# A change to a kernel

A Trainium2 kernel in Tile. Each change is traced through the code before it is run; then its result is given, and at the end why.

## The inputs

From the reference program:

~~~python
D_MODEL = 1024
BATCH = 1
SEQ = 1024
DEPTH = 1
MEM_LEN = 256
NORM_EPS = 1e-6
HALF_STEP = 0.5
D_FF = 2816
RWKV_HEADS = 8
RWKV_HEAD_DIM = 64
RWKV_WIDTH = RWKV_HEADS * RWKV_HEAD_DIM
DECAY_LORA = 64
AAA_LORA = 64
GATE_LORA = 128
RWKV_GN_EPS = 64e-5
RWKV_SIZES = (RWKV_WIDTH, RWKV_WIDTH, RWKV_WIDTH, DECAY_LORA, AAA_LORA, GATE_LORA)
RWKV_COLS = 3 * RWKV_WIDTH + DECAY_LORA + AAA_LORA + GATE_LORA
SWA_Q_HEADS = 8
SWA_KV_HEADS = 2
SWA_GROUP = SWA_Q_HEADS // SWA_KV_HEADS
SWA_HEAD_DIM = 64
SWA_SIZES = (SWA_Q_HEADS * SWA_HEAD_DIM, SWA_KV_HEADS * SWA_HEAD_DIM, SWA_KV_HEADS * SWA_HEAD_DIM)
SWA_COLS = SWA_Q_HEADS * SWA_HEAD_DIM + 2 * SWA_KV_HEADS * SWA_HEAD_DIM
WINDOW = 128
BLOCK = 128
ROPE_THETA = 500000.0
ROPE_DIM = SWA_HEAD_DIM // 4
MEM_HEADS = 4
MEM_HEAD_DIM = 128
MEM_WIDTH = MEM_HEADS * MEM_HEAD_DIM
N_BRANCH = 3
BRANCH_WIDTH = 512
IN_SIZES = (RWKV_COLS, SWA_COLS, MEM_WIDTH, N_BRANCH * D_MODEL)
NEG_INF = -1e30
~~~

The reference program's inputs, by name, type and shape:

~~~text
x: float32 [1, 1024, 1024]
mem: float32 [1, 256, 1024]
positions: int32 [1, 1024]
ffn1_pre_g: float32 [1, 1024]
ffn1_w_in: float32 [1, 1024, 5632]
ffn1_w_out: float32 [1, 2816, 1024]
ffn1_post_g: float32 [1, 1024]
mix_pre_g: float32 [1, 1024]
w_in: float32 [1, 1024, 6144]
gate_b: float32 [1, 3072]
rwkv_mu: float32 [1, 1792]
rwkv_w0: float32 [1, 512]
rwkv_w_up: float32 [1, 64, 512]
rwkv_a0: float32 [1, 512]
rwkv_a_up: float32 [1, 64, 512]
rwkv_g_up: float32 [1, 128, 512]
rwkv_k_k: float32 [1, 512]
rwkv_k_a: float32 [1, 512]
rwkv_r_k: float32 [1, 8, 64]
rwkv_gn_g: float32 [1, 512]
rwkv_gn_b: float32 [1, 512]
swa_sinks: float32 [1, 8]
mem_norm_g: float32 [1, 1024]
mem_w_kv: float32 [1, 1024, 1024]
w_branch: float32 [1, 3, 512, 1024]
w_out: float32 [1, 1024, 1024]
mix_post_g: float32 [1, 1024]
ffn2_pre_g: float32 [1, 1024]
ffn2_w_in: float32 [1, 1024, 5632]
ffn2_w_out: float32 [1, 2816, 1024]
ffn2_post_g: float32 [1, 1024]
~~~

## The kernel

This version passes the check below. Parts that the changes do not touch are left out, as marked.

~~~python
import contextlib
import numpy as np
import concourse.bacc as bacc
import concourse.bass as bass
import concourse.tile as tile
from concourse import mybir
from concourse.bass_utils import run_bass_kernel_spmd
F32 = mybir.dt.float32
F32R = mybir.dt.float32r
I32 = mybir.dt.int32
ALU = mybir.AluOpType
ACT = mybir.ActivationFunctionType
AXX = mybir.AxisListType.X
P = 128
T = 1024
TH = 512
D = 1024
KD = D // P
DFF = 2816
KF = DFF // P
MEM = 256
EPS = 1e-6
KO = KF // 2
OUT_PHASES = {"ffn1": ("a11", "s1", "s2", "s3", "s4", "a22", "a12"), "ffn2": ("a11", "s1", "s2", "s4", "s3", "a12", "a22")}
OUT_FACTOR = {"a11": "b11", "s1": "t1", "s2": "t2", "s4": "b22", "s3": "t3", "a12": "b21", "a22": "t4"}
FACTORS = ("b11", "t1", "t2", "b22", "t3", "b21", "t4")
OUT_BLOCKS = {"a11": (0,), "s1": (1, 2), "s2": (0,), "s3": (0, 1), "s4": (3,), "a22": (2,), "a12": (3,)}
OUT_AHEAD = 12
FOURTH = 4
OUT_RAWS = {"ffn1": 2, "ffn2": 4}
FIRST = {"ffn1": 16, "ffn2": 14}
UNSCALED = 8
WARM = 14
MIX_FIRST = (12, 13, 8, 4)
FILL = (18, 19, 14, 15)
HALVES = ((0, 0, TH), (1, 0, TH))
TAIL = ((0, 0, TH // 2), (0, TH // 2, TH))
NPAIR = 4
MAIN_PSUM = ("po", "px", "py", "pr", "pgate", "pq", "pb", "pw")
OPS = 8
KEEP = KO - OPS
RAWS = 4
KH = KD // 2
BRANCHES = (0, 2, 1)
ATT_BLOCKS = (18, 19, 14, 15, 16, 17, 20, 21, 22, 23)
GATES_EARLY = 13
GATES_FIRST = 8
GATES_MEM = 6
ATT_ROW = {f: i for i, f in enumerate(ATT_BLOCKS)}
NEG = -1e30
C = 64
NC_ = T // C
DECAY = float(np.exp(-0.5))
GN_EPS = 64e-5
THETA = 500000.0
def _two_pi_parts():
    rest, parts = 2.0 * np.pi, []
    for _ in range(2):
        parts.append(float(np.ldexp(np.floor(np.ldexp(rest, 8 + 11 * len(parts))), -8 - 11 * len(parts))))
        rest -= parts[-1]
    return parts + [float(np.float32(rest))]
TWO_PI_PARTS = _two_pi_parts()
VECS = [
# ... lines 64 to 68 left out
VOFF = {}
# ... lines 70 to 73 left out
NVEC = _o
class Builder:
    def __init__(self, nc, tc, io):
        self.nc, self.tc, self.io = nc, tc, io
# ... lines 78 to 118 left out
    def raw_half(self, stage):
        pool, tag, bufs = {None: (self.wpool, "w_raw", RAWS), "in": (self.stage_pool, "t", 8), "out": (self.stage_pool, "w_raw2", self.out_raws)}[stage]
        return pool.tile([P, TH], F32, tag=tag, name="w_raw", bufs=bufs).rearrange("p (k c) -> p k c", c=P)
    def raw(self):
        used = self.raw_pos - len(self.raw_ready)
        while self.raw_pos < min(used + RAWS, len(self.raws)):
            src, stage = self.raws[self.raw_pos]
            if stage not in (None, self.stage):
                break
            t = self.raw_half(stage)
            self.nc.sync.dma_start(t, src)
            self.raw_ready.append(t)
            self.raw_pos += 1
            self.raw_then.get(self.raw_pos, lambda: None)()
        return self.raw_ready.pop(0)
    def operand(self, x, engine=None, pool=None):
        bufs = KEEP if pool else OPS
        pool = pool or self.wpool
        hi = pool.tile([P, 4, P], F32R, tag="w_hi", name="w_hi", bufs=bufs)
        self.nc.scalar.copy(hi, x)
        lo = pool.tile([P, 4, P], F32R, tag="w_lo", name="w_lo", bufs=bufs)
        (engine or self.nc.vector).tensor_tensor(lo, x, hi.bitcast(F32), ALU.subtract)
        return hi, lo
    def operands(self):
        V, G = self.nc.vector, self.nc.gpsimd
        for name, i in self.seq:
# ... lines 145 to 158 left out
            if kind in ("rest", "pair"):
                b1, b2 = self.raw(), self.raw()
                s = self.wpool.tile([P, 4, P], F32, tag="w_sum", name="w_sum", bufs=1)
# ... lines 162 to 170 left out
    def out_operand(self, name, ph, i):
        V = self.nc.vector
# ... lines 173 to 175 left out
        if ph == "s1":
# ... lines 177 to 179 left out
            s = self.qpool.tile([P, TH], F32, tag=tag, name="w_sum", bufs=bufs).rearrange("p (k c) -> p k c", c=P)
# ... lines 181 to 192 left out
    def prefetch(self):
        with self.tc.high_priority(offset=self.lead):
            while self.op_pos < self.op_base + OPS:
                o = next(self.gen, None)
                if o is None:
                    return
                self.ops_ready.append(o)
                self.op_pos += 1
    def take(self, name, i, hold=False):
        if not hold:
            self.op_base = self.op_use
        self.prefetch()
        key, op = self.ops_ready.pop(0)
        assert key == (name, i), (key, name, i)
        self.op_use += 1
        return op
    def strip(self, name, i, hold=False):
        a = self.take(name, i, hold)
        return a, self.take(name, i, True)
    @staticmethod
    def block(w, k):
        return tuple(t[:, k % 4] for t in w[k // 4])
    def vec(self, name, j=0):
        o, n = VOFF[name]
        return self.vecs[:, o + j : o + j + 1]
    def mm3(self, out, w, x, first, last, **kw):
        (wh, wl), (xh, xl) = w, x
        mm = self.nc.tensor.matmul
        mm(out, wh, xh, start=first, stop=False, **kw)
        mm(out, wh, xl, start=False, stop=False, **kw)
        mm(out, wl, xh, start=False, stop=last, **kw)
    def project(self, w, u, outs):
        for k in range(KD):
            for h, o in outs.items():
                self.mm3(o, self.block(w, k), u[k][h], k == 0, k == KD - 1)
    def product(self, ps, w, x, first=False, last=False):
        for k in range(KH):
            self.mm3(ps, tuple(t[:, k] for t in w), x[k], first and k == 0, last and k == KH - 1, skip_group_check=True)
    def psum(self, name="mm", tag=None):
        tag = tag or ("mm" if name in MAIN_PSUM else "bg")
        return self.pmm.tile([P, TH], F32, tag=tag, name=name, bufs=4)
    def rstd(self, sqs, width, pool, n=TH, columns=False, quick=False, between=None, tag=None):
        nc = self.nc
        V = nc.vector
# ... lines 237 to 243 left out
        m, y, hm, q = (pool.tile([P, 4], F32, tag="rs" + t, name="rs" + t, bufs=2)[:, :nb] for t in "myhq")
# ... lines 245 to 266 left out
    def split(self, x, hi, lo):
        self.nc.scalar.copy(hi, x)
        self.nc.vector.tensor_tensor(lo, x, hi.bitcast(F32), ALU.subtract)
    def sum_squares(self, xs, pool):
        nc = self.nc
        n = xs[0].shape[1]
        acc = None
        for x in xs:
            sq = pool.tile([P, n], F32, tag=f"sq{n}", name="sq", bufs=3)
            nc.scalar.activation(sq, x, ACT.Square)
            if acc is None:
                acc = sq
            else:
                nc.vector.tensor_tensor(acc, acc, sq, ALU.add)
        return acc
    def pre_norm(self, x, part, gname, u, pool, tag=None, between=None):
        h, lo, hi = part
        xs = [t[h][:, lo:hi] for t in x]
        rs = self.rstd([self.sum_squares(xs, pool)], D, pool, hi - lo, tag=tag, between=between)[:, : hi - lo]
        for k in range(KD):
            if lo == 0:
                u[k][h] = self.u_tile(), self.u_tile()
            t = pool.tile([P, TH], F32, tag="un", name="un", bufs=2)[:, : hi - lo]
            self.nc.vector.scalar_tensor_tensor(t, xs[k], self.vec(gname, k), rs, ALU.mult, ALU.mult)
            self.split(t, *(y[:, lo:hi] for y in u[k][h]))
    def u_tile(self, dtype=F32R):
        return self.upool.tile([P, TH], dtype, tag="u", name="u")
    def acc_tiles(self):
        out = self.new_u()
        for h in (0, 1):
            for k in range(KD):
                out[k][h] = self.qpool.tile([P, TH], F32, tag="acc", name="acc", bufs=16)
        return out
    def project_first(self, u, h, raw, f):
        w, o = self.strip("win", f), self.psum("pr")
        self.project(w, u, {h: o})
        self.nc.scalar.copy(raw[:, 8 + h * TH : 8 + (h + 1) * TH], o)
    def factors_norm(self, xs, part, gname, pool, rs=None):
        h, lo, hi = part
        xs = [x[h][:, lo:hi] for x in xs]
        if rs is None:
            rs = self.rstd([self.sum_squares(xs, pool)], D, pool, hi - lo)[:, : hi - lo]
        for k in (0, 4, 1, 5, 2, 6, 3, 7):
            self.nc.vector.scalar_tensor_tensor(xs[k], xs[k], self.vec(gname, k), rs, ALU.mult, ALU.mult)
    def factors_first(self, xs):
        self.fs = {"b11": [], "b21": []}
        for k in range(KD):
            if k < KH:
                hi, lo = self.u_tile(), self.u_tile()
            else:
                hi, lo = (self.qpool.tile([P, TH], F32R, tag="r2", name="r2", bufs=8) for _ in (0, 1))
            self.split(xs[k][0], hi, lo)
            self.fs["b11" if k < KH else "b21"].append((hi, lo))
    def factors_begin(self, pool):
        fs = self.fs
        for n in ("t2", "b22", "t1"):
            fs[n] = [(self.u_tile(), self.u_tile()) for _ in range(KH)]
        self.t3, self.t2 = ([pool.tile([P, TH], F32, tag="t", name="t", bufs=8) for _ in range(KH)] for _ in (0, 1))
    def quarters(self, xs):
        return ([xs[k + a][h] for k in range(KH)] for h in (0, 1) for a in (0, KH))
    def factors_part(self, xs, part, pool):
        V = self.nc.vector
# ... lines 329 to 335 left out
        for k in range(KH):
            t1 = pool.tile([P, TH], F32, tag="up" if k < 2 else "m1", name="t1", bufs=2)
            V.tensor_tensor(*cut(t1, x12[k], x11[k]), ALU.subtract)
            self.split(*cut(t1, *fs["t1"][k]))
    def factors_end(self, xs):
        V = self.nc.vector
        fs = self.fs
        x11, x21, x12, x22 = self.quarters(xs)
        quarter = lambda: self.qpool.tile([P, TH], F32R, tag="acc", name="f", bufs=16)
        for k in range(KH):
            V.tensor_tensor(self.t2[k], x21[k], self.t2[k], ALU.subtract)
        fs["t3"] = [(quarter(), quarter()) for _ in range(KH)]
        fs["t4"] = [(quarter(), quarter()) for _ in range(KH)]
        for x, n in ((self.t3, "t3"), (x22, "b22"), (self.t2, "t4")):
            for k in range(KH):
                self.split(x[k], *fs[n][k])
    def unscaled_gates(self, f, x, pool, first_d):
# ... lines 353 to 355 left out
        def split(ks):
            for k in ks:
                hi, lo = raw[k]
                g = self.vec(f + "_pre_g", k)
                nc.scalar.activation(hi, x[k][0], ACT.Copy, scale=g)
                V.scalar_tensor_tensor(lo, x[k][0], g, hi.bitcast(F32), ALU.mult, ALU.subtract)
        def scale(t, ps):
            with self.tc.high_priority(offset=self.urgent):
                V.tensor_tensor(t, ps, rs, ALU.mult)
        m_tile = lambda: pool.tile([P, TH], F32, tag="t", name="m1", bufs=8)
        pair = lambda j, evict=None, between=None: self.gate_pair(f, j, lower, upper, pool, m_tile, evict, between)
        def scaled(j):
            for i, (m, g) in enumerate(pair(j, scale)):
                self.store_first(first_d, j + i, m, g, g)
# ... lines 370 to 387 left out
    def gate_pair(self, f, j, lower, upper, pool, m_tile, evict=None, between=None, silu=False):
        def copy(t, ps, func=ACT.Copy):
            with self.tc.high_priority(offset=self.urgent):
                self.nc.scalar.activation(t, ps, func)
# ... lines 392 to 400 left out
        for i, ps in enumerate(pss):
            self.product(ps, self.take(f + "_upper", j + i), upper, last=True)
            gs.append(pool.tile([P, TH], F32, tag="gate", name="g", bufs=5))
            copy(gs[-1], ps, ACT.Silu) if silu else (evict or copy)(gs[-1], ps)
        return list(zip(ms, gs))
    def store_first(self, first_d, j, m, g, x=None):
        if x is not None:
            self.nc.scalar.activation(g, x, ACT.Silu)
        self.nc.gpsimd.dma_start(first_d[j, 0], m)
        self.nc.gpsimd.dma_start(first_d[j, 1], g)
    def gates_ahead(self, f, j, pool, first_d):
        px = lambda: pool.tile([P, TH], F32, tag="px", name="m1", bufs=3)
        for i, (m, g) in enumerate(self.gate_pair(f, j, self.fs["b11"], self.fs["b21"], pool, px, silu=True)):
            self.store_first(first_d, j + i, m, g)
    def ffn_in(self, f, x, fact_d, first_d, parts, norm, pre=None):
        nc, V = self.nc, self.nc.vector
        with self.tc.tile_pool(reuse_waits="tile", name="ffn_in", bufs=2) as pool:
# ... lines 418 to 430 left out
    def ffn_in_gate(self, name, j, pool):
        nc, fs = self.nc, self.fs
        px, py = self.psum("px"), self.psum("py")
        self.product(px, self.take(name, j), fs["b11"], True)
        x = pool.tile([P, TH], F32, tag="px", name="m1", bufs=3)
        with self.tc.high_priority(offset=self.urgent):
            nc.scalar.copy(x, px)
        self.product(py, self.take(name, j), fs["b21"], True, True)
        g = pool.tile([P, TH], F32, tag="gate", name="g", bufs=5)
# ... lines 440 to 443 left out
    def ffn_in_pair(self, f, j, pool, fact_d, first_d):
        nc, fs = self.nc, self.fs
        V = nc.vector
        ahead = j < FIRST[f]
        name = f + ("_rest" if ahead else "_pair")
        if ahead:
            px = self.psum("px")
            m1 = pool.tile([P, TH], F32, tag="m1", name="m1", bufs=2)
            g0 = pool.tile([P, TH], F32, tag="gate", name="g", bufs=5)
            nc.sync.dma_start(m1, first_d[j, 0])
            nc.sync.dma_start(g0, first_d[j, 1])
            with self.tc.high_priority(offset=self.lead):
                nc.scalar.copy(px, m1)
        else:
            px, _, g0 = self.ffn_in_gate(name, j, pool)
        def out(ps, what):
            t = pool.tile([P, TH], F32, tag="px", name=what, bufs=3)
            with self.tc.high_priority(offset=self.lead):
                nc.scalar.copy(t, ps)
            return t
        pz = self.psum("pz")
# ... lines 465 to 469 left out
        up = pool.tile([P, TH], F32, tag="up", name="up", bufs=2)
# ... lines 471 to 473 left out
        g1 = pool.tile([P, TH], F32, tag="gate", name="g", bufs=5)
# ... lines 475 to 478 left out
        temp = lambda n: pool.tile([P, TH], F32, tag="t", name=n, bufs=8)
# ... lines 480 to 501 left out
    def out_hidden(self, f, fact_d):
        for ph in OUT_PHASES[f]:
            for i in range(KO):
                x = self.qpool.tile([P, TH], F32, tag="hid", name="hid", bufs=3)
                self.nc.sync.dma_start(x, fact_d[FACTORS.index(OUT_FACTOR[ph]), i])
                hi, lo = self.u_tile(), self.u_tile()
                self.split(x, hi, lo)
                yield hi, lo
    def out_next(self):
        with self.tc.high_priority(offset=self.lead):
            while len(self.hid_ready) <= OUT_AHEAD:
                x = next(self.hid_gen, None)
                if x is None:
                    break
                self.hid_ready.append(x)
        return self.hid_ready.pop(0)
    def out_step(self, ps, w, x, first, last, cols=slice(0, TH), ms=range(4)):
        for m in ms:
            self.mm3(ps[m][:, cols], tuple(t[:, m] for t in w), tuple(t[:, cols] for t in x), first, last, skip_group_check=True)
    def out_evict(self, ph, ps, acc, cols=slice(0, TH)):
        o, h = {"a11": (0, 0), "a12": (0, 0), "s2": (0, 1), "s4": (0, 1), "s1": (4, 1), "s3": (4, 1), "a22": (4, 0)}[ph]
        for m in range(4):
            if h not in acc[o + m]:
                acc[o + m][h] = self.qpool.tile([P, TH], F32, tag="acc", name="acc", bufs=16)
            out, p = acc[o + m][h][:, cols], ps[m][:, cols]
            with self.tc.high_priority(offset=self.urgent if ph == "s2" else self.lead):
                if ph in ("a11", "s1", "s2", "a22"):
                    self.nc.scalar.copy(out, p)
                else:
                    self.nc.vector.tensor_tensor(out, p, out, ALU.add)
# ... lines 532 to 538 left out
        def operands(ph, i, keep):
            if keep and i < len(kept):
                return kept[i]
            x = self.take(f + "_out", (ph, i)), self.out_next()
            if keep:
                kept.append(x)
            return x
        def steps(ph, a, b, part=None, keep=False):
            cols = slice(*part[1:]) if part else slice(0, TH)
            if a == 0 and ph == phases[0]:
                a = FOURTH
                first = [operands(ph, i, keep) for i in range(a)]
                for ms in (range(3), (3,)):
                    for i in range(a):
                        self.out_step(banks[ph], *first[i], i == 0, False, cols, ms)
            for i in range(a, b):
                w, x = operands(ph, i, keep)
                self.out_step(banks[ph], w, x, i == 0 and ph in ("s1", "a12"), i == KO - 1 and ph in ("s4", "a22", "a12"), cols)
        def begin(ph):
            if ph in ("a11", "s1", "a12"):
                banks[ph] = [self.psum("po" if ph == "a11" else "pu") for _ in range(4)]
            else:
                banks[ph] = banks["s1" if ph == "s4" else "a11"]
        def phase(ph):
            begin(ph)
            steps(ph, 0, KO)
            self.out_evict(ph, banks[ph], acc)
# ... lines 566 to 600 left out
    def residual(self, res, part, tile):
        h, lo, hi = part
        xr = []
        for k in range(KD):
            t = tile()[:, lo:hi]
            self.nc.sync.dma_start(t, res[:, k, h * TH + lo : h * TH + hi])
            xr.append(t)
        return xr
    def res_tile(self):
        return self.qpool.tile([P, TH], F32, tag="r2", name="x_re", bufs=8)
    def post_norm(self, acc, part, gcol, xr, pool, save=None, tag=None, sq=None, banks=(), between=None):
# ... lines 612 to 616 left out
        with self.tc.high_priority(offset=self.urgent if end else 0):
            sq = sq or self.sum_squares(xs, pool)
            for k in banks:
                x, xs[k] = xs[k], self.qpool.tile([P, TH], F32, tag="acc", name="acc", bufs=16)[:, lo:hi]
                nc.scalar.copy(xs[k], x)
        rs = self.rstd([sq], D, pool, hi - lo, quick=end, between=self.between if end else between, tag=tag)[:, : hi - lo]
        for k in range(KD):
# ... lines 624 to 629 left out
    def new_u(self):
        return [{} for _ in range(KD)]
    def mixer_consts(self, cp):
        nc, io = self.nc, self.io
        V = nc.vector
        self.lora = cp.tile([P, 512], F32, name="lora")
        nc.scalar.dma_start(self.lora, io["lora"])
        self.g_up = cp.tile([P, 512], F32, name="g_up")
        nc.scalar.dma_start(self.g_up, io["g_up"])
        self.center = cp.tile([P, C], F32, name="center")
        for q in (0, 64):
            V.tensor_scalar(self.center[q : q + 64], self.ident[q : q + 64, q : q + 64], 1.0 / C, None, ALU.subtract)
        self.bones = cp.tile([P, P], F32, name="bones")
        V.memset(self.bones, 0.0)
        for q in (0, 64):
            V.memset(self.bones[q : q + 64, q : q + 64], 1.0)
        self.gmask = cp.tile([P, 2, C], F32, name="gmask")
# ... lines 647 to 651 left out
        self.neg_kk = cp.tile([P, NPAIR], F32, name="neg_kk")
        o = VOFF["rwkv_k_k"][0]
        V.tensor_scalar(self.neg_kk, self.vecs[:, o : o + 4], -1.0, None, ALU.mult)
        self.half_ka, self.half_w0, self.half_a0 = (cp.tile([P, NPAIR], F32, name="half_" + n) for n in ("ka", "w0", "a0"))
# ... lines 656 to 658 left out
        self.one_ka = cp.tile([P, NPAIR], F32, name="one_ka")
        V.tensor_scalar(self.one_ka, self.half_ka, -1.0, 1.0, ALU.mult, ALU.add)
        self.half_gb = cp.tile([P, 24], F32, name="half_gb")
        o = VOFF["gate_b"][0]
        V.tensor_scalar(self.half_gb, self.vecs[:, o : o + 24], 0.5, None, ALU.mult)
        self.ln_half = cp.tile([P, 1], F32, name="ln_half")
        V.memset(self.ln_half, float(np.log(0.5)))
        self.sinks = cp.tile([P, 8], F32, name="sinks")
        nc.scalar.dma_start(self.sinks, io["sinks"])
        self.rope_c = cp.tile([P, 2], F32, name="rope_c")
        nc.scalar.dma_start(self.rope_c, io["rope_c"])
        self.half_pi = cp.tile([P, 1], F32, name="half_pi")
        V.memset(self.half_pi, float(np.pi / 2))
        self.wmask = cp.tile([P, 2 * P], F32, name="wmask")
# ... lines 673 to 677 left out
        self.gn_eps = cp.tile([P, 1], F32, name="gn_eps")
        V.memset(self.gn_eps, GN_EPS)
    def rwkv_block(self, f, u, out):
# ... lines 681 to 683 left out
        else:
# ... lines 685 to 687 left out
            for h in (0, 1):
                nc.scalar.copy(raw[:, 8 + h * TH : 8 + (h + 1) * TH], ps[h])
        cur, before = (self.chunked(raw[:, i : i + T], out) for i in (8, 7))
        nc.vector.tensor_tensor(out, before, cur, ALU.subtract)
        nc.vector.scalar_tensor_tensor(out, out, self.vec("rwkv_mu", f), cur, ALU.mult, ALU.add)
    def raw_tile(self):
        raw = self.rawpool.tile([P, T + 8], F32, tag="raw", name="raw", bufs=len(MIX_FIRST))
        self.nc.gpsimd.memset(raw[:, 0:8], 0.0)
        return raw
    @staticmethod
    def chunked(x, like):
        return x.rearrange("p (c t) -> p c t", t=C) if len(like.shape) == 3 else x
    def rwkv_prep(self, u, pool, pk_d, ab_d, bonus_d):
        nc = self.nc
        V, S = nc.vector, nc.scalar
        t4 = lambda n: pool.tile([P, T], F32, tag="t4", name=n)
        ch = lambda x: x.rearrange("p (c t) -> p c t", t=C)
        smask = pool.tile([P, T], mybir.dt.bfloat16, name="smask", bufs=1)
        nc.gpsimd.memset(smask, 1.0)
        nc.gpsimd.memset(ch(smask)[:, :, 0:1], 0.0)
        low = pool.tile([P, T], F32, name="low", bufs=1)
# ... lines 709 to 712 left out
        S.activation(self.sg, gd, ACT.Tanh, scale=0.5)
        V.tensor_scalar(self.sg, self.sg, 1.0, None, ALU.add)
        for p in range(NPAIR):
            pk = pool.tile([P, NC_, 5, C], F32, tag="pk", name="pk", bufs=2)
# ... lines 717 to 719 left out
            for h in (0, 1):
                cols = slice(h * TH, (h + 1) * TH)
                for dst, rows, bias in ((sz, slice(0, 64), self.half_w0), (a, slice(64, 128), self.half_a0)):
                    ps = self.psum("lora")
                    nc.tensor.matmul(ps, self.lora[rows, p * P : (p + 1) * P], low[rows, cols], start=True, stop=True)
                    S.activation(dst[:, cols], ps, ACT.Tanh, scale=0.5, bias=bias[:, p : p + 1])
            V.tensor_scalar(sz, sz, 1.0, None, ALU.add)
# ... lines 727 to 732 left out
            em = sz
            S.copy(self.wc[:, :, p], ch(ep)[:, :, C - 1])
            k = t4("k")
            self.rwkv_block(4 + p, u, k)
# ... lines 737 to 740 left out
            for h in (0, 1):
                cols = slice(h * TH, (h + 1) * TH)
                ps = self.psum("ss")
                nc.tensor.matmul(ps, self.bones, n2[:, cols], start=True, stop=True)
                V.tensor_scalar(n2[:, cols], ps, 1e-24, None, ALU.max)
            S.activation(n2, n2, ACT.Ln)
# ... lines 747 to 756 left out
            for half in (0, 1):
                ps = self.psum("ab")
                for c in range(8):
                    for q in (0, 1):
                        rows = slice(q * 64, q * 64 + 64)
                        cc = half * 8 + c
                        nc.tensor.matmul(ps[rows, c * C : (c + 1) * C], pk[rows, cc, q, :], pk[rows, cc, 2, :], start=True, stop=True)
                ab = pool.tile([P, 8, C], F32, tag="ab", name="ab", bufs=1)
                V.tensor_tensor(ab, ps.rearrange("p (c t) -> p c t", t=C), self.gmask[:, 0:1, :].broadcast_to([P, 8, C]), ALU.mult)
# ... lines 766 to 771 left out
            for h in (0, 1):
                cols = slice(h * TH, (h + 1) * TH)
                ps = self.psum("rk")
                nc.tensor.matmul(ps, self.bones, m[:, cols], start=True, stop=True)
                V.tensor_tensor(ch(r[:, cols]), ch(ps), v[:, h * 8 : (h + 1) * 8, :], ALU.mult)
            nc.scalar.dma_start(bonus_d[p], r)
            nc.scalar.dma_start(pk_d[:, :, p].rearrange("c p x -> p c x"), pk.rearrange("p c a t -> p c (a t)"))
    def rwkv_invert(self, pool, ab_d, inv_d):
        nc = self.nc
        V = nc.vector
        x = pool.tile([P, C, C], F32, name="inv", bufs=1)
        nc.sync.dma_start(x, ab_d.rearrange("c p q s t -> (c p q) s t"))
        for j in range(1, C - 1):
            n = C - 1 - j
            tmp = pool.tile([P, C * C // 4], F32, tag="itmp", name="itmp", bufs=1)
# ... lines 787 to 791 left out
    def rwkv_chain(self, pool, pk_d, inv_d, y):
        nc = self.nc
        V, S, G = nc.vector, nc.scalar, nc.gpsimd
        mm = nc.tensor.matmul
        sv = None
        lo, hi = slice(0, 64), slice(64, 128)
        ROWS = (lo, hi)
        W4 = NPAIR * C
        v3 = lambda ps, a=0: ps[:, a : a + W4].rearrange("p (n t) -> p n t", t=C)
        for c in range(NC_):
            f = pool.tile([P, NPAIR, 5, C], F32, tag="f", name="f", bufs=3)
            nc.sync.dma_start(f, pk_d[c])
            d = pool.tile([P, NPAIR, C], F32, tag="dinv", name="dinv", bufs=2)
            for q in (0, 1):
                nc.sync.dma_start(d[ROWS[q]], inv_d[c, :, q].rearrange("p s t -> s p t"))
            gz = pool.tile([P, 2, NPAIR, 2, C], F32, tag="gz", name="gz", bufs=2)
            bk = pool.tile([P, 2, NPAIR, C], F32, tag="bk", name="bk", bufs=2)
            uv = pool.tile([P, 2, NPAIR, C], F32, tag="uv", name="uv", bufs=2)
            if sv is None:
                sv = pool.tile([P, 2, NPAIR, C], F32, tag="sv", name="sv", bufs=2)
                G.memset(sv[lo, 0], 0.0)
                G.memset(sv[hi, 1], 0.0)
            grams = [self.psum("gram") for _ in ROWS]
            for p in range(NPAIR):
                for q in (0, 1):
                    mm(grams[q][:, p * P : (p + 1) * P], f[ROWS[q], p, 0:2, :].rearrange("p a t -> p (a t)"),
                       f[ROWS[q], p, 2:4, :].rearrange("p a t -> p (a t)"), start=True, stop=True)
            pts = [self.psum("bkt") for _ in ROWS]
            for p in range(NPAIR):
                for q in (0, 1):
                    nc.tensor.transpose(pts[q][:, p * C : (p + 1) * C], f[ROWS[q], p, 0:2, :].rearrange("p a t -> p (a t)"),
                                        self.ident[ROWS[q], ROWS[q]])
            pv = self.psum("vt", "mm")
            for p in range(NPAIR):
                for q in (0, 1):
                    mm(pv[ROWS[1 - q], p * C : (p + 1) * C], f[ROWS[q], p, 4, :], self.center[ROWS[q]], start=True, stop=True)
            for q in (0, 1):
                V.tensor_tensor(gz[:, q], grams[q].rearrange("p (n a t) -> p n a t", a=2, t=C),
                                self.gmask.rearrange("p a t -> p () a t").broadcast_to([P, NPAIR, 2, C]), ALU.mult)
                G.tensor_copy(gz[ROWS[q], q, :, 0, :], f[ROWS[q], :, 2, :])
                S.copy(bk[:, q], v3(pts[q]))
            for q in (0, 1):
                o = ROWS[1 - q]
                S.copy(uv[o, q], v3(pv)[o])
                S.copy(sv[o, q], v3(pv)[o])
            pz = self.psum("z")
            for p in range(NPAIR):
                for q in (1, 0):
                    mm(pz[ROWS[q], p * C : (p + 1) * C], gz[:, q, p, 0, :], sv[:, q, p, :], start=True, stop=True)
            z = pool.tile([P, NPAIR, C], F32, tag="z", name="z", bufs=2)
            V.tensor_copy(z, v3(pz))
            sw = pool.tile([P, NPAIR, C], F32, tag="sw", name="sw", bufs=2)
            for q in (0, 1):
                w = self.wc[ROWS[q], c, :].rearrange("p n -> p n ()").broadcast_to([64, NPAIR, C])
                G.tensor_tensor(sw[ROWS[q]], sv[ROWS[q], q], w, ALU.mult)
            pu = self.psum("uu")
            for p in range(NPAIR):
                for q in (0, 1):
                    mm(pu[ROWS[q], p * C : (p + 1) * C], d[ROWS[q], p, :], z[ROWS[q], p, :], start=True, stop=True)
            V.tensor_copy(uv[lo, 0], v3(pu)[lo])
            V.tensor_copy(uv[hi, 1], v3(pu)[hi])
            if c < NC_ - 1:
                pS = self.psum("st")
                for p in range(NPAIR):
                    for q in (1, 0):
                        mm(pS[ROWS[q], p * C : (p + 1) * C], bk[:, q, p, :], uv[:, q, p, :], start=True, stop=True)
                t = pool.tile([P, NPAIR, C], F32, tag="ts", name="ts", bufs=2)
                V.tensor_tensor(t, v3(pS), self.wc[:, c, :].rearrange("p n -> p n ()").broadcast_to([P, NPAIR, C]), ALU.mult)
                sv2 = pool.tile([P, 2, NPAIR, C], F32, tag="sv", name="sv", bufs=2)
                for q in (0, 1):
                    V.tensor_tensor(sv2[ROWS[q], q], t[ROWS[q]], sw[ROWS[q]], ALU.add)
            py = self.psum("y")
            outs = [(p, q, py[ROWS[q], p * C : (p + 1) * C]) for p in range(NPAIR) for q in (0, 1)]
            for p, q, o in outs:
                mm(o, sv[ROWS[q], q, p, :], f[ROWS[q], p, 3, :], start=p == 0, stop=False, skip_group_check=True)
            for p, q, o in outs:
                mm(o, uv[:, q, p, :], gz[:, q, p, 1, :], start=False, stop=p == NPAIR - 1, skip_group_check=True)
            S.copy(y[:, :, c * C : (c + 1) * C], v3(py))
            if c < NC_ - 1:
                sv = sv2
    def rwkv_finish(self, pool, y, bonus_d, ya_d):
        nc = self.nc
        V, S = nc.vector, nc.scalar
        rs = pool.tile([P, NPAIR, T], F32, name="yrs", bufs=1)
        halves = [(p, slice(h * TH, (h + 1) * TH)) for p in range(NPAIR) for h in (0, 1)]
        for p, cols in halves:
            sq = pool.tile([P, TH], F32, tag="fin", name="ysq", bufs=3)
            S.activation(sq, y[:, p, cols], ACT.Square)
            ps = self.psum("var")
            nc.tensor.matmul(ps, self.bones, sq, start=True, stop=True)
            S.activation(rs[:, p, cols], ps, ACT.Ln, bias=self.gn_eps, scale=1.0 / C)
        for p in range(NPAIR):
            S.activation(rs[:, p], rs[:, p], ACT.Exp, scale=-0.5)
        for p, cols in halves:
            bo = pool.tile([P, TH], F32, tag="fin", name="bo_in", bufs=3)
# ... lines 887 to 890 left out
            pg = self.psum("gup")
            nc.tensor.matmul(pg, self.g_up[:, p * P : (p + 1) * P], self.sg[:, cols], start=True, stop=True)
            V.scalar_tensor_tensor(r, pg, 0.25, r, ALU.mult, ALU.mult)
            nc.sync.dma_start(ya_d[:, p, cols], r)
    def gate_block(self, g, u, pool, gate_d):
        ps = {h: self.psum("pgate") for h in (0, 1)}
        self.project(self.strip("win", 24 + g), u, ps)
        self.gate_out(g, ps, pool, gate_d)
    def gate_out(self, g, ps, pool, gate_d):
        t = pool.tile([P, T], F32, tag="gate", name="gate", bufs=2)
        for h in (0, 1):
            self.nc.scalar.activation(t[:, h * TH : (h + 1) * TH], ps[h], ACT.Tanh, scale=0.5, bias=self.half_gb[:, g : g + 1])
        self.nc.sync.dma_start(gate_d[g], t)
    def gate_blocks_by_half(self, gs, u, pool, gate_d, between):
        ws = [self.strip("win", 24 + g, n > 0) for n, g in enumerate(gs)]
        ps = [{h: self.psum("pgate") for h in (0, 1)} for _ in gs]
        for h in (0, 1):
            for w, p in zip(ws, ps):
                self.project(w, u, {h: p[h]})
            if h == 0:
                out = between()
        for g, p in zip(gs, ps):
            self.gate_out(g, p, pool, gate_d)
        return out
    def memory_load(self, pool):
        self.mem_x = pool.tile([P, KD, MEM], F32, name="mem_x", bufs=1)
        for a in (0, KH):
            self.nc.sync.dma_start(self.mem_x[:, a : a + KH], self.io["memT"][:, a : a + KH])
    def memory_norm(self, pool):
        nc, x = self.nc, self.mem_x
        V = nc.vector
        self.mem_hi = pool.tile([P, KD, MEM], F32R, name="mem_hi", bufs=1)
        self.mem_lo = pool.tile([P, KD, MEM], F32R, name="mem_lo", bufs=1)
# ... lines 924 to 928 left out
        for a in (0, KH):
            sq = pool.tile([P, KH, MEM], F32, tag="mem_sq", name="mem_sq", bufs=1)
            nc.scalar.activation(sq, x[:, a : a + KH], ACT.Square)
            s = pool.tile([P, MEM], F32, tag="mem_ss", name="mem_ss", bufs=2)
            V.tensor_reduce(s, sq.rearrange("p k t -> p t k"), AXX, ALU.add)
            self.mem_parts.append(s)
    def memory_kv(self, pool, km_d, vm_d, between):
        nc = self.nc
        V = nc.vector
        hi, lo = self.mem_hi, self.mem_lo
        ps, col = self.rstd(self.mem_parts, D, pool, MEM, True, between=between)
        rs = pool.tile([P, MEM], F32, name="mem_rs", bufs=1)
        nc.scalar.copy(rs, ps[:, :MEM])
        for h in range(4):
            w = self.strip("mkv_k", h)
# ... lines 944 to 946 left out
            t = pool.tile([P, MEM], F32, tag="km", name="km", bufs=2)
            with self.tc.high_priority(offset=self.lead):
                V.tensor_tensor(t, ps[:, :MEM], rs, ALU.mult)
            nc.sync.dma_start(km_d[:, h], t)
        pv = [self.psum("pq") for _ in (0, 1)]
        for s in range(4):
            w = [tuple(x.rearrange("p b c -> p (b c)") for x in op) for op in self.strip("mkv_v", s)]
            for a in (0, 1):
                k = 2 * s + a
                for i in (0, 1):
                    cols = slice(i * P, (i + 1) * P)
                    self.mm3(pv[i], (hi[:, k, cols], lo[:, k, cols]), w[a], k == 0, k == KD - 1)
        for i in (0, 1):
            t = pool.tile([P, 512], F32, tag="vm", name="vm", bufs=2)
            nc.scalar.activation(t, pv[i], ACT.Copy, scale=col[:, i : i + 1])
            nc.scalar.dma_start(vm_d[:, i], t)
    def rope_tables(self, pool, cos, sin):
        nc, io = self.nc, self.io
        V = nc.vector
        n = pool.tile([P, T], F32, name="turns", bufs=1)
        nc.scalar.dma_start(n.bitcast(I32), io["pos"].broadcast_to([P, T]))
        ang = pool.tile([P, T], F32, name="ang", bufs=1)
# ... lines 969 to 980 left out
    def rotate(self, x, sw, cos, sin):
        V = self.nc.vector
        V.tensor_tensor(x, x, cos, ALU.mult)
        V.tensor_tensor(sw, sw, sin, ALU.mult)
        V.tensor_tensor(x, x, sw, ALU.add)
    def load_swapped(self, sw, src, e):
        for q in (0, 64):
            e.dma_start(sw[q : q + 8], src[q + 8 : q + 16])
            e.dma_start(sw[q + 8 : q + 16], src[q : q + 8])
    def att_block(self, f, u, pool, att_d, halves, width=T):
        nc = self.nc
        ps = {h: self.psum("pq") for h in halves}
        self.project(self.strip("win", f), u, ps)
        n = len(halves) * TH
        t = pool.tile([P, width], F32, tag="gate", name="att", bufs=2)[:, :n]
        for i, h in enumerate(halves):
            nc.scalar.copy(t[:, i * TH : (i + 1) * TH], ps[h])
        nc.sync.dma_start(att_d[ATT_ROW[f], :, halves[0] * TH : halves[0] * TH + n], t)
    def swa(self, pool, att_d, cos, sin, kd, vt, yb_d):
        nc = self.nc
        V, S = nc.vector, nc.scalar
        mm = nc.tensor.matmul
        sws = [pool.tile([P, 4, P], F32, name=f"qsw{i}", bufs=1) for i in (0, 1)]
        for t in sws:
            nc.gpsimd.memset(t, 0.0)
        for b in range(T // P):
# ... lines 1007 to 1010 left out
            qs = pool.tile([P, 4, P], F32, tag="qs", name="qs", bufs=2)
# ... lines 1012 to 1017 left out
            sc = pool.tile([P, 8, 2 * P], F32, tag="sc", name="sc", bufs=2)
            for kv in (0, 1):
                for q in (0, 1):
                    ps = self.psum("sc")
                    rows = slice(q * 64, q * 64 + 64)
                    for j in (0, 1):
                        mm(ps[:, j * n : (j + 1) * n], qs[rows, kv * 2 + j], kd[kv][rows, kcols], start=True, stop=True)
                    i = (kv * 2 + q) * 2
                    V.scalar_tensor_tensor(sc[:, i : i + 2, :n], ps[:, : 2 * n].rearrange("p (j k) -> p j k", k=n), 0.125,
                                           self.wmask[:, w0:].rearrange("p k -> p () k").broadcast_to([P, 2, n]), ALU.mult, ALU.add)
            st = pool.tile([P, 5, 8], F32, tag="st", name="st", bufs=2)
# ... lines 1029 to 1040 left out
            pt = pool.tile([P, 8, 2, P], F32, tag="pt", name="pt", bufs=2)
            for kv in (0, 1):
                for q in (0, 1):
                    i = (kv * 2 + q) * 2
                    ps = self.psum("ptr")
                    for j in (0, 1):
                        for kt in range(nk):
                            a = (j * nk + kt) * P
                            nc.tensor.transpose(ps[:, a : a + P], sc[:, i + j, kt * P : (kt + 1) * P], self.ident)
                    S.copy(pt[:, i : i + 2, :nk, :], ps[:, : 2 * nk * P].rearrange("p (j k c) -> p j k c", j=2, k=nk))
            ps = self.psum("pv")
            for kv in (0, 1):
                for q in (0, 1):
                    i = (kv * 2 + q) * 2
                    for kt in range(nk):
                        blk = b - nk + 1 + kt
                        mm(ps[q * 64 : q * 64 + 64, kv * 2 * P : (kv + 1) * 2 * P], vt[:, blk, kv * 64 : kv * 64 + 64],
                           pt[:, i : i + 2, kt, :], start=kt == 0, stop=kt == nk - 1)
            self.y_out(ps, yb_d, b, pool)
    def y_out(self, ps, y_d, b, pool):
        t = pool.tile([P, 4, P], F32, tag="yo", name="yo", bufs=2)
        self.nc.scalar.copy(t, ps.rearrange("p (j c) -> p j c", c=P))
        self.nc.sync.dma_start(y_d[:, :, b * P : (b + 1) * P], t)
    def mem_attention(self, pool, att_d, km, vm, yc_d):
        nc = self.nc
        V, S = nc.vector, nc.scalar
        mm = nc.tensor.matmul
        scale = float(128 ** -0.5)
        for b in range(T // P):
            banks = []
            qm = pool.tile([P, 4, P], F32, tag="qs", name="qm", bufs=2)
            nc.gpsimd.dma_start(qm, att_d[6:10, :, b * P : (b + 1) * P].rearrange("j p t -> p j t"))
            st = pool.tile([P, 3, 4], F32, tag="mst", name="mst", bufs=2)
            for a in (0, 1):
                ps = self.psum("msc")
                for j in (0, 1):
                    mm(ps[:, j * MEM : (j + 1) * MEM], qm[:, 2 * a + j], km[:, 2 * a + j], start=True, stop=True)
                V.tensor_reduce(st[:, 0, 2 * a : 2 * a + 2], ps.rearrange("p (j k) -> p j k", k=MEM), AXX, ALU.max)
                banks.append(ps)
            V.tensor_scalar(st[:, 1], st[:, 0], -scale, None, ALU.mult)
            pr = pool.tile([P, 4, MEM], F32, tag="sc", name="mp", bufs=2)
# ... lines 1082 to 1087 left out
            pt = pool.tile([P, 4, 2, P], F32, tag="pt", name="mpt", bufs=2)
            for a in (0, 1):
                ps = self.psum("mptr")
                for j in (0, 1):
                    for kt in (0, 1):
                        nc.tensor.transpose(ps[:, (j * 2 + kt) * P : (j * 2 + kt + 1) * P], pr[:, 2 * a + j, kt * P : (kt + 1) * P], self.ident)
                S.copy(pt[:, 2 * a : 2 * a + 2], ps.rearrange("p (j k c) -> p j k c", j=2, k=2))
            ps = self.psum("mpv")
            for h in range(4):
                for kt in (0, 1):
                    mm(ps[:, h * P : (h + 1) * P], vm[:, kt, h * P : (h + 1) * P], pt[:, h, kt, :], start=kt == 0, stop=kt == 1)
            self.y_out(ps, yc_d, b, pool)
    def load_y(self, y_d, tile, tile_in):
        out = [[(tile(), tile()) for _ in range(4)] for _ in (0, 1)]
        for h in (0, 1):
            for k in range(4):
                t = tile_in()
                self.nc.sync.dma_start(t, y_d[:, k, h * TH : (h + 1) * TH])
                self.split(t, *out[h][k])
        return out
    def branch(self, i, y, pool, gate_d, mg, halves=(0, 1), between=None):
        for q in range(4):
            w = self.strip("wb", 4 * i + q)
            parts = [(h,) for h in halves] if q == 3 and between else [halves]
            for n, part in enumerate(parts):
                if n:
                    out = between()
                self.branch_strip(i, q, w, y, pool, gate_d, mg, part)
        return out if between else None
    def branch_strip(self, i, q, w, y, pool, gate_d, mg, halves):
        nc = self.nc
        V = nc.vector
        n = len(halves) * TH
        cols = slice(halves[0] * TH, halves[0] * TH + n)
        for o2 in (0, 1):
            o = 2 * q + o2
            g = pool.tile([P, T], F32, tag="gate", name="gin", bufs=2)[:, :n]
# ... lines 1125 to 1136 left out
    def mixer_first(self, u, pool, att_d):
        self.first = [self.raw_tile() for _ in MIX_FIRST]
        for raw, f in zip(self.first, MIX_FIRST):
            yield self.project_first(u, 1, raw, f)
        for f in FILL:
            yield self.att_block(f, u, pool, att_d, (1,), TH)
        for raw, f in zip(self.first, MIX_FIRST):
            yield self.project_first(u, 0, raw, f)
    def mixer(self, u, cp, close_raws, att_d, gate_d, km_d, vm_d):
# ... lines 1146 to 1151 left out
        self.wc = cp.tile([P, NC_, NPAIR], F32, name="wc")
        self.sg = cp.tile([P, T], F32, name="sg")
        with tc.tile_pool(reuse_waits="tile", name="prep", bufs=6) as pool:
            self.rwkv_prep(u, pool, pk_d, ab_d, bonus_d)
        close_raws()
        with tc.tile_pool(reuse_waits="tile", name="gates", bufs=2) as gp:
            with tc.tile_pool(reuse_waits="tile", name="mem", bufs=1) as mp:
                self.memory_load(mp)
                self.memory_norm(mp)
                with tc.tile_pool(reuse_waits="tile", name="inv", bufs=1) as pool:
# ... lines 1162 to 1167 left out
            with tc.tile_pool(reuse_waits="tile", name="chain", bufs=2) as pool:
                y = pool.tile([P, NPAIR, T], F32, name="y", bufs=1)
# ... lines 1170 to 1173 left out
            with tc.tile_pool(reuse_waits="tile", name="att", bufs=1) as ap, tc.tile_pool(name="attw", bufs=2) as pool:
                cos = ap.tile([P, T], F32, name="cos")
                sin = ap.tile([P, T], F32, name="sin")
                kd = [ap.tile([P, T], F32, name=f"kd{i}") for i in (0, 1)]
                vt = ap.tile([P, T // P, P], F32, name="vt")
                km = ap.tile([P, 4, MEM], F32, name="km_in")
                vm = ap.tile([P, 2, 512], F32, name="vm_in")
                nc.sync.dma_start(km, km_d)
                nc.sync.dma_start(vm, vm_d)
                with tc.tile_pool(reuse_waits="tile", name="tables", bufs=1) as p2:
                    self.rope_tables(p2, cos, sin)
                with tc.tile_pool(reuse_waits="tile", name="kv", bufs=1) as p2:
                    k = p2.tile([P, T], F32, name="k_in")
                    nc.sync.dma_start(k, att_d[0])
                    sw = p2.tile([P, T], F32, name="k_sw")
# ... lines 1189 to 1194 left out
                with tc.tile_pool(reuse_waits="tile", name="v", bufs=1) as p2:
                    v = p2.tile([P, T], F32, name="v_in")
                    nc.sync.dma_start(v, att_d[1])
                    for a in (0, 1):
                        ps = self.psum("vtr")
                        for b in range(4):
                            nc.tensor.transpose(ps[:, b * P : (b + 1) * P], v[:, (a * 4 + b) * P : (a * 4 + b + 1) * P], self.ident)
                        nc.scalar.copy(vt[:, a * 4 : a * 4 + 4], ps.rearrange("p (b c) -> p b c", c=P))
                self.mem_attention(pool, att_d, km, vm, y_d[2])
                self.swa(pool, att_d, cos, sin, kd, vt, y_d[1])
                for g in range(GATES_EARLY, 22):
                    self.gate_block(g, u, gp, gate_d)
                with tc.tile_pool(reuse_waits="tile", name="yin", bufs=4) as p2:
                    i = BRANCHES[0]
                    yin = lambda: p2.tile([P, TH], F32, tag="yin", name="yin", bufs=4)
# ... lines 1210 to 1214 left out
    def last_branches(self, mg, gate_d, y_d):
        merged = self.new_u()
        with self.tc.tile_pool(reuse_waits="tile", name="branch", bufs=2) as pool:
            tile = lambda: pool.tile([P, TH], F32R, tag="y", name="y", bufs=16)
            with self.tc.high_priority(offset=self.lead):
                y = self.load_y(y_d[BRANCHES[2]], tile, self.res_tile)
            for h in (0, 1):
                self.branch(BRANCHES[2], y, pool, gate_d, mg, (h,))
                for o in range(KD):
                    last = h == 1 and o == KD - 1
                    hi = self.u_tile()
                    lo = self.qpool.tile([P, TH], F32R, tag="hid", name="hid", bufs=3) if last else self.u_tile()
# ... lines 1227 to 1229 left out
    def u_by_half(self, dtype):
        out = self.new_u()
        for h in (0, 1):
            for k in range(KD):
                out[k][h] = self.u_tile(dtype)
        return out
    def out_projection(self, merged, acc):
        for part in HALVES:
            h, lo, hi = part
            for o in range(KD):
                w = self.strip("wout", o)
                ps = self.psum("pw")
                for k in range(KD):
                    self.mm3(ps[:, : hi - lo], self.block(w, k), tuple(t[:, lo:hi] for t in merged[k][h]), k == 0, k == KD - 1)
                self.nc.scalar.copy(acc[o][h][:, lo:hi], ps[:, : hi - lo])
            yield part
    def warm(self, x):
        nc = self.nc
        with self.tc.high_priority(offset=self.urgent):
            nc.vector.memset(x, 0.0)
            nc.scalar.activation(x[:, :1], x[:, :1], ACT.Square)
            ps = self.psum("ps_ms")
            for _ in range(WARM):
                nc.tensor.matmul(ps[:, :P], x[:, P : 2 * P], x[:, 2 * P : 3 * P], start=True, stop=True)
    def build(self):
        nc, tc, io = self.nc, self.tc, self.io
        with contextlib.ExitStack() as outer, tc.tile_pool(reuse_waits="tile", name="consts", bufs=1) as cp, \
             tc.tile_pool(reuse_waits="tile", name="w", bufs=1) as self.wpool, \
             tc.tile_pool(reuse_waits="tile", name="pmm", bufs=8, space=bass.MemoryType.PSUM) as self.pmm:
            self.plan()
            self.vecs = cp.tile([P, NVEC], F32, name="vecs")
            nc.scalar.dma_start(self.vecs, io["vecs"])
            self.ones = cp.tile([P, 1], F32, name="ones")
            nc.vector.memset(self.ones, 1.0)
            self.ident = cp.tile([P, P], F32, name="ident")
            nc.gpsimd.memset(self.ident, 1.0)
            nc.gpsimd.affine_select(self.ident, self.ident, [[1, P]], ALU.is_equal, 0.0, base=0, channel_multiplier=-1)
            self.post1 = cp.tile([P, 8], F32, name="post1")
            nc.vector.tensor_scalar(self.post1, self.vecs[:, VOFF["ffn1_post_g"][0]:][:, :8], 0.5, None, ALU.mult)
            self.post2 = cp.tile([P, 8], F32, name="post2")
# ... lines 1270 to 1278 left out
            self.upool = outer.enter_context(tc.tile_pool(reuse_waits="tile", name="u", bufs=32, side="right"))
            quarters = lambda: tc.tile_pool(reuse_waits="tile", name="quarters", bufs=16, side="right")
            u = self.new_u()
            with quarters() as self.qpool:
# ... lines 1283 to 1294 left out
                mixc = consts.enter_context(tc.tile_pool(reuse_waits="tile", name="mixc", bufs=1))
                self.rawpool = raws.enter_context(tc.tile_pool(reuse_waits="tile", name="raws", bufs=len(MIX_FIRST)))
                self.mixer_consts(mixc)
                with tc.tile_pool(reuse_waits="tile", name="ffn_out", bufs=2) as pool:
# ... lines 1299 to 1318 left out
            with quarters() as self.qpool:
# ... lines 1320 to 1324 left out
                with tc.tile_pool(reuse_waits="tile", name="out_proj", bufs=2) as pool:
# ... lines 1326 to 1329 left out
                def ready(part, pool):
                    post(part, [t[:, part[1] : part[2]] for t in xr], pool)
                    self.factors_norm(x, part, "ffn2_pre_g", pool)
                self.ffn_in("ffn2", x, fact_d, first_d, projection, ready)
                with tc.tile_pool(reuse_waits="tile", name="ffn_out", bufs=2) as pool, \
                     tc.tile_pool(reuse_waits="tile", name="keep", bufs=KEEP) as self.keep:
# ... lines 1336 to 1346 left out
def _strips(w):
    k, n = w.shape
    return np.ascontiguousarray(w.reshape(k // P, P, n // P, P).transpose(2, 1, 0, 3))
def _out_strips(w):
    q = w.reshape(KO, 2, P, 2, 4, P).transpose(0, 2, 3, 1, 4, 5)
    return np.ascontiguousarray(np.stack([q[:, :, 0, 0], q[:, :, 1, 0], q[:, :, 1, 1], q[:, :, 0, 1]], axis=2))
def _feature_major(x):
    t, d = x.shape
    return np.ascontiguousarray(x.T.reshape(d // P, P, t).transpose(1, 0, 2))
def _rope_constants():
    f = np.float32(THETA) ** (-np.arange(0, 16, 2, dtype=np.float32) / np.float32(16))
    c = np.zeros((P, 2), np.float32)
    for q in (0, 64):
        for r in range(16):
            c[q + r] = f[r % 8], (-1.0 if r < 8 else 1.0)
    return c
# ... lines 1363 to 1384 left out
def make(arrays):
    nc = bacc.Bacc("TRN2", target_bir_lowering=False, num_devices=1)
    io = {}
    for name, a in arrays.items():
        io[name] = nc.dram_tensor(f"in_{name}", a.shape, mybir.dt.from_np(a.dtype), kind="ExternalInput").ap()
    io["out"] = nc.dram_tensor("out", [P, KD, T], F32, kind="ExternalOutput").ap()
    with tile.TileContext(nc) as tc:
        Builder(nc, tc, io).build()
    return nc
def kernel(**inputs):
    arrays = host_inputs(inputs)
    nc = make(arrays)
    r = run_bass_kernel_spmd(nc, [{f"in_{n}": a for n, a in arrays.items()}], core_ids=[0])
    out = r.results[0]["out"]
    return np.ascontiguousarray(out.transpose(1, 0, 2).reshape(D, T).T.reshape(1, T, D))
~~~

## The check

Each version is built for the chip and then run in the instruction-level simulator with its race detector on. The run must end, and the outputs must be finite and agree with the reference within bounds. A version can fail by a data race, a semaphore race, a deadlock, NaN or inf, wrong values, a read of memory that it has not written, or a refusal by the build. The simulator fills memory that was never written with NaN and refuses most reads of bytes that still belong to an earlier tile. Tile gives a tile its slot at its first write; tiles of one tag take their slots in the order in which the code first writes them, while other ready work may be reordered; a deadlock over slots is found when the kernel is built.

## Change 1, to the kernel above

~~~diff
--- before.py
+++ after.py
@@ -816,12 +816,12 @@
                 for q in (0, 1):
                     mm(grams[q][:, p * P : (p + 1) * P], f[ROWS[q], p, 0:2, :].rearrange("p a t -> p (a t)"),
                        f[ROWS[q], p, 2:4, :].rearrange("p a t -> p (a t)"), start=True, stop=True)
-            pts = [self.psum("bkt") for _ in ROWS]
+            pt = self.psum("bkt")
             for p in range(NPAIR):
                 for q in (0, 1):
-                    nc.tensor.transpose(pts[q][:, p * C : (p + 1) * C], f[ROWS[q], p, 0:2, :].rearrange("p a t -> p (a t)"),
+                    nc.tensor.transpose(pt[:, q * W4 + p * C : q * W4 + (p + 1) * C], f[ROWS[q], p, 0:2, :].rearrange("p a t -> p (a t)"),
                                         self.ident[ROWS[q], ROWS[q]])
-            pv = self.psum("vt", "mm")
+            pv = self.psum("vt")
             for p in range(NPAIR):
                 for q in (0, 1):
                     mm(pv[ROWS[1 - q], p * C : (p + 1) * C], f[ROWS[q], p, 4, :], self.center[ROWS[q]], start=True, stop=True)
@@ -829,7 +829,7 @@
                 V.tensor_tensor(gz[:, q], grams[q].rearrange("p (n a t) -> p n a t", a=2, t=C),
                                 self.gmask.rearrange("p a t -> p () a t").broadcast_to([P, NPAIR, 2, C]), ALU.mult)
                 G.tensor_copy(gz[ROWS[q], q, :, 0, :], f[ROWS[q], :, 2, :])
-                S.copy(bk[:, q], v3(pts[q]))
+            S.copy(bk, pt.rearrange("p (q n t) -> p q n t", q=2, t=C))
             for q in (0, 1):
                 o = ROWS[1 - q]
                 S.copy(uv[o, q], v3(pv)[o])
~~~

### Trace

1. The hunks, in order.
- Hunk 1a: two PSUM tiles `pts` (tag "bg") become one tile `pt = self.psum("bkt")`, tag "bg", [128, 512] fp32.
- Hunk 1b: each transpose writes `pt[:, q * W4 + p * C : q * W4 + (p + 1) * C]` instead of `pts[q][:, p * C : (p + 1) * C]`.
- Hunk 1c: `pv` loses the explicit tag "mm"; "vt" is not in `MAIN_PSUM`, so it takes "bg".
- Hunk 2: two per-q ScalarE copies become one `S.copy(bk, pt.rearrange(...))` after the q loop.

2. Shapes and coverage. `W4 = NPAIR * C` = 256. Columns: p=0,q=0 gives 0:64; p=0,q=1 gives 256:320; p=1,q=0 gives 64:128; p=3,q=1 gives 448:512. The eight ranges are disjoint and fill 512 columns, 2 KiB, exactly one bank. The input `f[ROWS[q], p, 0:2, :]` is [64, 128], so each output is [128, 64] on all 128 partitions. Every byte of `pt` has a writer before the copy.

3. The copy. `"p (q n t) -> p q n t"` with q=2, t=64 gives n=4, shape [128, 2, 4, 64], equal to `bk`. Column q*256 + n*64 + t lands in `bk[:, q, n, t]`, which is where `v3(pts[q])` put it. ScalarE may read PSUM, and the write is fp32 into SBUF. `bk` is next read by `mm(pS..., bk[:, q, p, :], ...)`, traced after the copy, so the read-after-write dependency is tracked. The mapping of values is unchanged.

4. Written-bits. Does one transpose spoil another's columns? A clear of the bank touches bits, not data; each column range is written once, and nothing accumulates in `pt`. The previous contents of the bank cannot enter a transpose that starts afresh, and the packing of four transposes in one bank only grows to eight. No numeric fault arises from the bits.

5. Slots of "bg", `bufs=4`. Before: grams ×2, pts ×2, pz, pu, pS, py, eight per chunk. After: grams ×2, pt, pv, pz, pu, pS, py, again eight (seven at c=15, no pS). Chunk 0: gram0, gram1, pt, pv take four slots. `pz` needs a fifth: gram0 is released after `V.tensor_tensor(gz[:, q], grams[q]...)`, which needs only the gram matmuls and a `gz` slot. `pu` can take gram1's slot, `pS` the slot of `pt` after the copy, `py` that of `pv` after the `uv`/`sv` copies. Each of those readers precedes the needing tile in program order. Chunk 1's grams follow releases of `pz` and `pu`, read by `V.tensor_copy` in chunk 0. Since tiles of one tag are first written in code order, no cycle forms inside the function. The interleaving with gate blocks is left out in `mixer`; the change removes one user of "mm".

6. `pv` itself. Its matmuls read rows `ROWS[q]` and write partitions `ROWS[1 - q]`: q=0 writes 64:128, q=1 writes 0:64. The two row tiles share a bank but never a quadrant. For these two row tiles the change of tag changes only which bank holds `pv`.

7. Row tiles on `pt`. Can two TensorE writes into this bank overlap in time? For q=0 the operands `f[lo...]` and `self.ident[lo, lo]` start at partition 0, row tile 0:64. For q=1 they start at partition 64, row tile 64:128. The loop `for p ...: for q in (0, 1):` alternates them: (p0,q0), (p0,q1), (p1,q0), on to (p3,q1). Both write `pt[:, ...]`, all four quadrants of the same bank.

8. What orders them? The Trainium skill, "TensorE: Matmul & The Clock Gate", states that matmuls start and end in program order, but those on distinct row groups run concurrently, a few nanoseconds apart. The Trainium skill, "PSUM — Partial Sum Buffer", states that different row tiles must not access one bank at the same time, that software has to synchronise them, and that such writes of one tiling mode into one bank × quadrant raise the collision error at four or more fp32 columns per matmul; here each has 64. Disjoint columns do not help. Tile gives two TensorE instructions queue order only, and relied on `pts` being two live tiles in two banks to keep the row tiles apart, as `grams` still does. The new code has no semaphore, and no data dependency between (p0,q0) and (p0,q1): the column ranges 0:64 and 256:320 do not overlap.

9. Weighing. Shapes, coverage, written-bits and slots close in steps 2 to 6. The remaining fault is adjacent transposes from row tiles 0 and 64 writing one bank × quadrant unsynchronised, first at c=0, p=0, and repeated in every chunk on every schedule. The forecast is a PSUM bank conflict reported as a data race.

Verdict before the run: it fails with a data race (chance of passing: 17 in 100).

### Result

The version failed with a data race.

~~~text
PsumBankConflict: PSUM bank conflict (core 0): PE WRITE(bkt_9611) and the earlier PE WRITE(bkt_9611) both use PSUM bank 2, partitions 0-31, and nothing orders them: the earlier instruction is PE instruction #4689 and engine PE is only synchronized with PE instructions through #4584. PSUM collision: two Tensor Engine matmuls from different row tiles (stationary operands at SBUF partitions 0 and 64, tiling mode 64x128) write the same PSUM bank quadrant (partitions 0-127 and 0-127) without ordering. The PE array runs different row tiles of one tiling mode concurrently; on trn2 this is NRT error 1004 (PSUM_COLLISION) at 4 or more fp32 columns per matmul and silently wrong sums at 1-2 columns.
Prior Instruction I-9612 :  PE Matmult out=[dt.float32@bkt_9611_set:[[512, 128], [1, 64]]] in=[dt.float32@ident_68_set:[[128, 64], [1, 64]], dt.float32@f_9590_set:[[1280, 64], [1, 128]]] start_tensor_calc=True stop_tensor_calc=True is_transpose=True tile_size=(64, 128) tile_position=(0, 0) 
Current Instruction I-9613 :  PE Matmult out=[dt.float32@bkt_9611_set+256:[[512, 128], [1, 64]]] in=[dt.float32@ident_68_set+8256:[[128, 64], [1, 64]], dt.float32@f_9590_set+81920:[[1280, 64], [1, 128]]] start_tensor_calc=True stop_tensor_calc=True is_transpose=True tile_size=(64, 128) tile_position=(64, 0) 
~~~

## Trying a fix

Step 7 names it and step 8 gives the rule: I-9612 (tile_position (0, 0)) and I-9613 (tile_position (64, 0), output at `+256`) both write `bkt_9611`, PSUM bank 2, unordered. The conflict is transpose against transpose; neither the copy nor `pv` is involved. The patch puts both halves on one row tile.

~~~diff
--- before.py
+++ after.py
@@ -819,7 +819,5 @@
             pt = self.psum("bkt")
             for p in range(NPAIR):
-                for q in (0, 1):
-                    nc.tensor.transpose(pt[:, q * W4 + p * C : q * W4 + (p + 1) * C], f[ROWS[q], p, 0:2, :].rearrange("p a t -> p (a t)"),
-                                        self.ident[ROWS[q], ROWS[q]])
+                nc.tensor.transpose(pt[:, p * P : (p + 1) * P], f[:, p, 0:2, :].rearrange("p a t -> p (a t)"), self.ident)
             pv = self.psum("vt")
             for p in range(NPAIR):
@@ -830,5 +828,5 @@
                                 self.gmask.rearrange("p a t -> p () a t").broadcast_to([P, NPAIR, 2, C]), ALU.mult)
                 G.tensor_copy(gz[ROWS[q], q, :, 0, :], f[ROWS[q], :, 2, :])
-            S.copy(bk, pt.rearrange("p (q n t) -> p q n t", q=2, t=C))
+            S.copy(bk, pt.rearrange("p (n q t) -> p q n t", q=2, t=C))
             for q in (0, 1):
                 o = ROWS[1 - q]
~~~

Each of four transposes now takes all 128 rows of `f` and the full `ident`, so no two row tiles meet in `pt`. Output column p*128 + q*64 + t holds row q*64 + t of pair p, and `(n q t)` sends it to `bk[:, q, p, t]`. The bank stays fully written and the slot count stands. The risks are the permuted read in `S.copy` and `pv` on tag "bg", whose schedule is untested; both look small. Chance of passing: 92 in 100.

The patched version passed the check.

The run confirms that full-height transposes into one bank, the permuted `S.copy` and `pv` on tag "bg" pass together; no run tested the hunks singly, and the patched version was not run on a chip. The patch cures the fault: every writer of `pt` now spans all 128 rows, and no wait is added. It keeps the shared bank and the single copy. It gives up the pairs of transposes on two row tiles, which could run concurrently.

## Why change 1 failed

The deciding rule, stated by the message and by the Trainium skill, "PSUM — Partial Sum Buffer": different row tiles of one tiling mode must not write one bank × quadrant at once, and software must order them. In the passing kernel `pts = [self.psum("bkt") for _ in ROWS]` gave each row tile its own live tile, hence its own bank. By the message, such writes raise error 1004 on trn2 at 4 or more fp32 columns per matmul, here 64 (not run on a chip).

The trace in hindsight. Steps 7 and 8 decided it, and the message bears them out. Step 5 counted eight "bg" tiles per chunk but could not read the gate interleaving, which is left out in `mixer`; the failing version was built and ran, and the patched version passed with the same count, so no slot deadlock was found. Step 9's "first at c=0" is likely, since the message prints no chunk. Step 6, `pv` on disjoint quadrants, holds: the patched version keeps those matmuls and passed. The column map of step 3 was not run to the end, since the patch replaces it with another. The trace named no second fault, and none showed.

To carry over. When PSUM tiles are merged into one bank, compare the start partitions and the tiling mode of the operands of every TensorE instruction that writes it: writes from different row tiles of one tiling mode into the same bank × quadrant collide even at disjoint columns unless something orders them.
